# Attention kernel: TensorE loop extended over all groups with padding work and stand-in signals, separate trip counts per engine, and the query cast moved wholly to GpSimd

A Trainium2 kernel in Tile, reviewed for correctness before it was run.

## The reference

~~~python
import numpy as np
def setup_inputs():
    batch, heads, seq, dim = (8, 12, 1024, 64)
    return {'Q': np.random.randn(batch, heads, seq, dim).astype(np.float32), 'K': np.random.randn(batch, heads, seq, dim).astype(np.float32), 'V': np.random.randn(batch, heads, seq, dim).astype(np.float32), 'stride': 64}
def reference(Q: np.ndarray, K: np.ndarray, V: np.ndarray, stride: int) -> np.ndarray:
    batch, heads, seq, dim = Q.shape
    scale = 1.0 / np.sqrt(dim)
    result = np.zeros_like(V)
    for i in range(seq):
        attend_positions = np.arange(0, seq, stride)
        q = Q[:, :, i:i + 1, :].copy()
        k = K[:, :, attend_positions, :].copy()
        v = V[:, :, attend_positions, :].copy()
        scores = np.einsum('bhqd,bhkd->bhqk', q, k) * scale
        weights = np.exp(scores - np.max(scores, axis=-1, keepdims=True))
        weights = weights / (np.sum(weights, axis=-1, keepdims=True) + 1e-10)
        result[:, :, i, :] = np.einsum('bhqk,bhkd->bhqd', weights, v)[:, :, 0, :]
    return result.astype(np.float32)
import numpy as _np_drawn
_drawn = setup_inputs
def setup_inputs():
    _np_drawn.random.seed(228257001)
    return _drawn()
~~~

## The kernel before

This version passed the check below.

~~~python
import dataclasses
import math
from contextlib import ExitStack
import concourse.bass as bass
import concourse.tile as tile
from concourse import bass_utils, mybir
from concourse._compat import with_exitstack
FP32 = mybir.dt.float32
BF16 = mybir.dt.bfloat16
I16 = mybir.dt.int16
I32 = mybir.dt.int32
AF = mybir.ActivationFunctionType
ALU = mybir.AluOpType
def _ap_with(ap: bass.AP, new_ap, extra_offset: int = 0) -> bass.AP:
    return dataclasses.replace(
        ap, ap=[list(p) for p in new_ap], offset=ap.offset + extra_offset
    )
def _copy(nc, out: bass.AP, in_: bass.AP):
    sides = [
        mybir.BassSymbolicTensorAccessPattern(
            ap=side.ap, dtype=side.dtype, bass_ap=side,
            is_dma=True, for_custom_bir_dma=True,
        )
        for side in (in_, out)
    ]
    return nc.sync.add_instruction(
        mybir.InstDMACopy(
            name=nc.get_next_instruction_name(), engine=mybir.EngineType.SP,
            ins=sides[:1], outs=sides[1:], queue="qSPDynamicHW",
            mode="Copy",
        )
    )
class Program:
    ENGINES = ("PE", "DVE", "ACT", "POOL", "SP")
    LOOPS = ("PE", "DVE")
    def __init__(self, nc, tc, period, turns):
        self.nc, self.tc, self.ops = nc, tc, []
        self.period, self.turns = period, turns
        self.writer, self.readers = {}, {}
        self.steady = False
    def op(self, engine, fn, reads=(), writes=(), after=(), lane=None, gate=None, gates=(), turn=None, last=False):
        i = len(self.ops)
        deps, own = set(after), set()
        for k in reads:
            deps.add(self.writer.get(k))
            own.add(self.writer.get(k))
        for k in writes:
            deps.update(self.readers.get(k, ()))
            deps.add(self.writer.get(k))
            own.add(self.writer.get(k))
        deps.discard(None)
        for k in reads:
            self.readers.setdefault(k, []).append(i)
        for k in writes:
            self.writer[k], self.readers[k] = i, []
        steady = self.period * self.turns
        looped = engine in self.LOOPS and turn is not None and 0 <= turn < steady
        self.ops.append(dict(
            engine=engine, fn=fn, lane=lane or engine, deps=deps, own=own, turn=turn,
            gate=gate, gates=gates, last=last, looped=looped, first=not self.steady,
            later=engine in self.LOOPS and turn is not None and turn >= steady,
        ))
        return i
    def plan(self):
        known = {e: {} for e in self.ENGINES}
        before = {e: {} for e in self.ENGINES}
        signals = set()
        carriers = {}
        for i, o in enumerate(self.ops):
            if o["gate"]:
                carriers.setdefault(o["gate"], []).append(i)
        def learn(e, d):
            for k, v in self.ops[d]["done"].items():
                known[e][k] = max(known[e].get(k, -1), v)
        for i, o in enumerate(self.ops):
            e, waits, gate_waits = o["engine"], [], []
            for d in o["gates"]:
                assert d < i and self.ops[d]["gate"], (i, d)
                gate = self.ops[d]["gate"]
                gate_waits.append((gate, carriers[gate].index(d) + 1))
                learn(e, d)
            for d in sorted(o["deps"], reverse=True):
                p = self.ops[d]
                if p["lane"] == e and (e == "PE" or d not in o["own"]):
                    continue
                if known[e].get(p["lane"], -1) >= d:
                    continue
                assert not (o["looped"] or o["later"] or e == "PE"), ("needs more gates", i, e, d, p["lane"])
                while d is not None and self.ops[d]["gate"]:
                    later = (j for j in range(d + 1, i) if self.ops[j]["lane"] == p["lane"])
                    d = next(later, None)
                if d is None:
                    assert p["lane"] == e and o["first"], ("only a gate", i, e, p["gate"])
                    d = self.ops.index(p)
                    gate_waits.append((p["gate"], carriers[p["gate"]].index(d) + 1))
                else:
                    waits.append(d)
                learn(e, d)
            o["waits"], o["gates"] = waits, gate_waits
            signals.update(waits)
            done = dict(known[e])
            if o["lane"] == e:
                for k, v in before[e].items():
                    done[k] = max(done.get(k, -1), v)
                before[e] = done
            done[o["lane"]] = i
            o["done"] = done
        counts = {}
        for i, o in enumerate(self.ops):
            transfer = o["lane"] != o["engine"]
            o["step"] = 16 if transfer else int(i in signals or o["looped"] or o["later"] or o["last"])
            if o["gate"]:
                assert not transfer and i not in signals, (i, o)
                o["step"] = 0
            if o["step"]:
                counts[o["lane"]] = counts.get(o["lane"], 0) + o["step"]
            o["count"] = counts.get(o["lane"], 0)
        return counts, list(carriers)
    def emit(self):
        nc = self.nc
        engines = {
            "PE": nc.tensor, "DVE": nc.vector, "ACT": nc.scalar,
            "POOL": nc.gpsimd, "SP": nc.sync,
        }
        counts, names = self.plan()
        sems = {lane: nc.alloc_semaphore(f"at_{lane}") for lane in counts}
        gates = {name: nc.alloc_semaphore(f"gate_{name}") for name in names}
        taken = {}
        def put(o, back, *args):
            engine = engines[o["engine"]]
            for gate, n in o["gates"]:
                engine.wait_ge(gates[gate], n - back.get(gate, 0))
            for d in o["waits"]:
                p = self.ops[d]
                engine.wait_ge(sems[p["lane"]], p["count"])
            r = o["fn"](*args)
            if o["gate"]:
                r.then_inc(gates[o["gate"]], 1)
            elif o["step"]:
                r.then_inc(sems[o["lane"]], o["step"])
        with self.tc.tile_critical(no_gpsimd_drain=True):
            for e in ("ACT", "DVE", "POOL"):
                engines[e].addr_align(128, max_nops=0)
            for o in self.ops:
                if not (o["looped"] or o["later"]):
                    put(o, {})
            nc.sync.wait_ge(sems["ACT"], counts["ACT"])
            for e in self.LOOPS:
                mine = [o for o in self.ops if o["engine"] == e and o["looped"]]
                turns = [[o for o in mine if o["turn"] // self.period == t] for t in range(self.turns)]
                waited = [[n for o in turn for n in o["gates"]] for turn in turns]
                assert all(
                    [o["gate"] for o in turn] == [o["gate"] for o in turns[0]] and
                    [g for g, _ in w] == [g for g, _ in waited[0]]
                    for turn, w in zip(turns, waited)
                )
                back = {g: m - n for (g, n), (_, m) in zip(waited[0], waited[1])}
                assert all(
                    m - n == t * back[g]
                    for t, w in enumerate(waited) for (g, n), (_, m) in zip(waited[0], w)
                )
                with engines[e].Fori(0, self.turns) as turn:
                    for o in turns[0]:
                        put(o, {}, *([turn * self.period + o["turn"]] if e == "PE" else []))
                    for gate, n in back.items():
                        engines[e].sem_inc(gates[gate], -n)
                for gate, n in back.items():
                    assert gate not in taken
                    taken[gate] = n * self.turns
                for o in self.ops:
                    if o["engine"] == e and o["later"]:
                        put(o, taken, *([o["turn"]] if e == "PE" else []))
        stores = [(sems[lane], n) for lane, n in counts.items() if lane.startswith("out")]
        return stores, [*sems.values(), *gates.values()]
@with_exitstack
def kernel_body(
    ctx: ExitStack,
    tc: tile.TileContext,
    Q: bass.AP,
    K: bass.AP,
    V: bass.AP,
    stride: int,
    out: bass.AP,
):
    nc = tc.nc
    B, H, S, D = Q.shape
    NK = S // stride
    scale = 1.0 / math.sqrt(D)
    P = 128
    HG = 4
    NG = B * H // HG
    NC = NG // 2
    SD = S * D
    HK = HG * NK
    NT = 8
    NU = 16
    PERIOD = 2
    assert B * H == NG * HG and S == 1024 and D == 64 and NK == 16 and NG % PERIOD == 0
    QBUFS = 10
    OBUFS = 8
    AHEAD = 4
    sb = ctx.enter_context(tc.tile_pool(name="sb", bufs=1))
    ps = ctx.enter_context(tc.tile_pool(name="ps", bufs=1, space=bass.MemoryType.PSUM))
    edge = sb.tile([P, 32], FP32, name="edge")
    k_raw = sb.tile([P, NC, D], FP32, name="k_raw")
    v_raw = sb.tile([P, NC, D], FP32, name="v_raw")
    k_bf = sb.tile([P, NC, D], BF16, name="k_bf")
    identity = sb.tile([P, P], BF16, name="identity")
    qn = [sb.tile([P, 32 * D], FP32, name=f"qn{i}") for i in range(QBUFS)]
    qb = [sb.tile([P, 32 * D], BF16, name=f"qb{i}") for i in range(2)]
    out_all = [sb.tile([P, 2, 2, NU, D], FP32, name=f"out_sb{i}") for i in range(OBUFS // 2)]
    out_sb = [out_all[i // 2][:, i % 2] for i in range(OBUFS)]
    qt = [sb.tile([P, 32 * D], BF16, name=f"qt{i}") for i in range(2)]
    low = [sb.tile([P, NT * HG, NK], FP32, name=f"low{i}") for i in range(2)]
    ex = [sb.tile([P, NT * HG, NK], FP32, name=f"ex{i}") for i in range(2)]
    wn = [sb.tile([P, NT * HG, NK], BF16, name=f"wn{i}") for i in range(2)]
    wt_all = sb.tile([P, 2, NT // 2, 2, P], BF16, name="wt_all")
    wt = [wt_all[:, i] for i in range(2)]
    top = sb.tile([P, NT * HG], FP32, name="top")
    total = sb.tile([P, NT * HG], FP32, name="total")
    rec = [sb.tile([P, NT * HG], FP32, name=f"rec{i}") for i in range(2)]
    vm = [sb.tile([P, HG, D], BF16, name=f"vm{i}") for i in range(2)]
    k_t = sb.tile([P, NG, 2, HK], BF16, name="k_t")
    k_r = sb.tile([P, NC, D], BF16, name="k_r")
    v_bf = sb.tile([P, NC, D], BF16, name="v_bf")
    v_rep = sb.tile([P, NC, 2, D], BF16, name="v_rep")
    perm_v = sb.tile([P, 2, 2, 2, 2, NK], BF16, name="perm_v")
    spread = sb.tile([P, P], BF16, name="spread")
    s_sel = sb.tile([P, HG], BF16, name="s_sel")
    mask = sb.tile([P, HG, D], BF16, name="mask")
    sc_ps = [ps.tile([P, 512], FP32, name=f"sc{i}") for i in range(2)]
    wt_ps = [ps.tile([P, 512], FP32, name=f"wt_ps{i}") for i in range(2)]
    o_ps = ps.tile([P, 4, 512], FP32, name="o")
    prog = Program(nc, tc, PERIOD, (NG - 4) // PERIOD)
    op = prog.op
    stored = {}
    did = {}
    def load(g):
        n = 32
        op("SP", lambda: _copy(
            nc, qn[g % QBUFS],
            _ap_with(Q, [[HG * SD // n, n], [1, HG * SD // n]], g * HG * SD),
        ), writes=[f"qn{g % QBUFS}{h}" for h in range(2)], lane=f"q{g % QBUFS}")
    kv_src = [[stride * D, P], [2 * HG * SD, NC], [1, D]]
    def load_rows(name, tile_, src, lane):
        op("SP", lambda: nc.sync.dma_start(tile_, _ap_with(src, kv_src)),
           writes=[name], lane=lane)
    load_rows("k_raw", k_raw, K, f"out{OBUFS - 2}")
    load(0)
    load_rows("v_raw", v_raw, V, f"out{OBUFS - 1}")
    for g in range(1, QBUFS):
        load(g)
    op("POOL", lambda: nc.gpsimd.memset(identity, 0.0), writes=["identity"])
    op("POOL", lambda: nc.gpsimd.affine_select(
        out=identity, in_=identity, compare_op=ALU.not_equal, fill=1.0, base=0,
        pattern=[[-1, P]], channel_multiplier=1,
    ), reads=["identity"], writes=["identity"])
    id_v = identity.rearrange("p (c b a k) -> p c b a k", c=2, b=2, a=2)
    for c in range(2):
        for a in range(2):
            op("POOL", lambda c=c, a=a: nc.gpsimd.tensor_copy(
                out=perm_v[:, c, a],
                in_=id_v[:, c, :, a].unsqueeze(1).to_broadcast([P, 2, 2, NK]),
            ), reads=["identity"], writes=[f"perm{c}{a}"])
    op("POOL", lambda: nc.gpsimd.tensor_copy(
        out=spread.rearrange("p (u q h) -> p u q h", u=2, h=2),
        in_=identity.rearrange("p (u h q) -> p u q h", u=2, h=2),
    ), reads=["identity"], writes=["spread"])
    op("DVE", lambda: nc.vector.memset(k_t, 0.0),
       writes=[f"k_t{m}{c}{s}" for m in range(2) for c in range(2) for s in range(4)])
    op("DVE", lambda: nc.vector.memset(wt_all, 0.0), writes=[f"wt{i}" for i in range(2)])
    op("DVE", lambda: nc.vector.tensor_reduce(
        out=s_sel, in_=identity.rearrange("p (h s k) -> p s h k", h=2, s=4),
        op=ALU.max, axis=mybir.AxisListType.XY,
    ), reads=["identity"], writes=["s_sel"])
    op("POOL", lambda: nc.gpsimd.tensor_copy(
        out=mask, in_=s_sel.unsqueeze(2).to_broadcast([P, 4, D])
    ), reads=["s_sel"], writes=["mask"])
    halves = (slice(0, 4), slice(4, NC))
    def key_rows(m):
        part = halves[m]
        op("ACT", lambda: nc.scalar.copy(k_bf[:, part], k_raw[:, part]),
           reads=["k_raw"], writes=[f"k_bf{m}"])
        op("DVE", lambda: nc.vector.transpose(
            k_r[:, part].rearrange("p n d -> p (n d)").bitcast(I32),
            k_bf[:, part].rearrange("p n d -> p (n d)").bitcast(I32),
        ), reads=[f"k_bf{m}"], writes=[f"k_r{m}"])
    def keys(m, c, s):
        part = halves[m]
        hd = 2 * (s % 2) + s // 2
        src, dst, col = 32 * (2 * c + s % 2), 32 * hd, 32 * (s // 2) + NK * (s % 2)
        e, fn = (
            ("DVE", nc.vector.tensor_copy) if m else
            ("POOL", nc.gpsimd.tensor_copy) if s >= 2 else ("ACT", nc.scalar.copy)
        )
        op(e, lambda: fn(
            k_t[dst : dst + 32, 2 * part.start + c : 2 * part.stop : 2, :, col : col + NK],
            k_r[src : src + 32, part].rearrange(
                "p n (a k f) -> p a n f k", a=2, f=2
            )[:, s // 2],
        ), reads=[f"k_r{m}"] + ["mask", "turn"] * (e == "POOL"),
           writes=[f"k_t{m}{c}{s}"] + ["turn"] * (e == "POOL"))
    def value_rows(n):
        rows = o_ps[:, 2 * n : 2 * n + 2, 0 : NC // 2 * D].rearrange("p c (n d) -> p c n d", d=D)
        def sums():
            for c in range(2):
                r = nc.tensor.matmul(
                    rows[:, c], lhsT=perm_v[:, c].rearrange("p a e b k -> p (a e b k)"),
                    rhs=v_bf[:, 6 * n : 6 * n + 6], start=True, stop=True,
                )
            return r
        i = op("PE", sums, reads=["v_bf"] + [f"perm{c}{a}" for c in range(2) for a in range(2)],
               writes=[f"o{n}"], gates=[did["v_bf"]], gate="scored")
        op("DVE", lambda: nc.vector.tensor_copy(
            out=v_rep[:, 6 * n : 6 * n + 6].rearrange("p n c d -> p c n d"), in_=rows
        ), reads=[f"o{n}"], writes=[f"v_rep{n}"], gates=[i])
    def values(g):
        op("POOL", lambda: nc.gpsimd.tensor_tensor(
            out=vm[g % 2], in0=mask,
            in1=v_rep[:, g // 2, g % 2].unsqueeze(1).to_broadcast([P, HG, D]),
            op=ALU.mult,
        ), reads=["mask", "v_rep0", "v_rep1"], writes=[f"vm{g % 2}"])
    cut = 12
    def cast(g):
        q = qn[g % QBUFS].rearrange("p (h u d) -> p u h d", h=2, u=NU)
        b = qb[g % 2].rearrange("p (u h d) -> p u h d", u=NU, h=2)
        one = op("ACT", lambda: nc.scalar.copy(b[:, cut:], q[:, cut:]),
                 reads=[f"qn{g % QBUFS}1"], writes=[f"qb{g % 2}1"], gate="copied")
        two = op("POOL", lambda: nc.gpsimd.tensor_copy(out=b[:, :cut], in_=q[:, :cut]),
                 reads=[f"qn{g % QBUFS}0"] + ["turn"] * (g < 2),
                 writes=[f"qb{g % 2}0"] + ["turn"] * (g < 2), gate="cast")
        did["cast", g] = [one, two]
    def transpose(g, i=None):
        k_in = {0: "00", 1: "01"}.get(g)
        did["turned", g] = op(
            "DVE", lambda: nc.vector.transpose(qt[g % 2].bitcast(I32), qb[g % 2].bitcast(I32)),
            reads=[f"qb{g % 2}0", f"qb{g % 2}1"] + [f"k_t{k_in}{s}" for s in range(4) if k_in],
            writes=[f"qt{g % 2}"], gate="turned", gates=did["cast", g], turn=i)
    def scores(g, i=None):
        def products(i=None):
            k = g if i is None else i + 2
            q = qt[g % 2]
            sc = sc_ps[g % 2].rearrange("p (b a t k) -> p b t a k", b=NT // 2, a=2, t=2)
            for x in range(NT):
                for f in range(2):
                    r = nc.tensor.matmul(
                        sc[:, x // 2, x % 2], lhsT=q[:, 4 * D * x + f : 4 * D * (x + 1) : 2],
                        rhs=k_t[:, k, f], start=f == 0, stop=f == 1,
                    )
            return r
        did["scored", g] = op(
            "PE", products, reads=[f"qt{g % 2}"] + [f"k_t{int(g >= 8)}{g % 2}{j}" for j in range(4)],
            writes=[f"sc{g % 2}"], gates=[did["turned", g]], gate="scored", turn=i)
    def lowered(g, i=None):
        sc = sc_ps[g % 2].rearrange("p (x k) -> p x k", k=NK)
        maxima = op("DVE", lambda: nc.vector.tensor_reduce(
            out=top, in_=sc, op=ALU.max, axis=mybir.AxisListType.X,
        ), reads=[f"sc{g % 2}"], writes=["top"], gates=[did["scored", g]], gate="own", turn=i)
        op("DVE", lambda: nc.vector.tensor_tensor(
            out=low[g % 2], in0=sc, in1=top.unsqueeze(2).to_broadcast([P, NT * HG, NK]),
            op=ALU.subtract,
        ), reads=[f"sc{g % 2}", "top"], writes=[f"low{g % 2}"], gates=[maxima], turn=i)
    def raised(g):
        did["raised", g] = op("ACT", lambda: nc.scalar.activation(
            out=ex[g % 2], in_=low[g % 2], func=AF.Exp, bias=0.0, scale=scale,
        ), reads=[f"low{g % 2}"], writes=[f"ex{g % 2}"], gate="raised")
    def sums(g, i=None):
        added = op("DVE", lambda: nc.vector.tensor_reduce(
            out=total, in_=ex[g % 2], op=ALU.add, axis=mybir.AxisListType.X,
        ), reads=[f"ex{g % 2}"], writes=["total"], gates=[did["raised", g]], gate="own", turn=i)
        op("DVE", lambda: nc.vector.reciprocal(rec[g % 2], total),
           reads=["total"], writes=[f"rec{g % 2}"], gates=[added], turn=i)
    def weights(g):
        did["weighed", g] = op("POOL", lambda: nc.gpsimd.tensor_tensor(
            out=wn[g % 2], in0=ex[g % 2],
            in1=rec[g % 2].unsqueeze(2).to_broadcast([P, NT * HG, NK]), op=ALU.mult,
        ), reads=[f"ex{g % 2}", f"rec{g % 2}"], writes=[f"wn{g % 2}"], gate="weighed")
    def across(g, i=None):
        def products(i=None):
            w = wn[g % 2].rearrange("p x k -> p (x k)")
            for b in range(NT // 2):
                r = nc.tensor.matmul(
                    wt_ps[g % 2][:, P * b : P * b + P], lhsT=w[:, P * b : P * b + P],
                    rhs=spread, start=True, stop=True,
                )
            return r
        op(
            "PE", products, reads=[f"wn{g % 2}", "spread"], writes=[f"wt_ps{g % 2}"],
            gates=[did["weighed", g]], turn=i)
    def weight_rows(g):
        for a in range(2):
            rows = slice(HK * a, HK * a + HK)
            did["evened", g] = op("ACT", lambda rows=rows: nc.scalar.copy(
                wt[g % 2][rows, :, :, rows],
                wt_ps[g % 2][rows].rearrange("p (b u q) -> p b u q", b=NT // 2, u=2),
            ), reads=[f"wt_ps{g % 2}"], writes=[f"wt{g % 2}{a}"], gate="evened" if a else None)
    def outputs(g, i=None):
        for n in range(2):
            def products(i=None, n=n):
                for b in range(2 * n, 2 * n + 2):
                    o = o_ps[:, b].rearrange("p (t u c) -> p u t c", t=2, u=2)
                    for u in range(2):
                        r = nc.tensor.matmul(
                            o[:, u], lhsT=wt[g % 2][:, b, u],
                            rhs=vm[g % 2].rearrange("p (t c) d -> p t (c d)", t=2),
                            start=True, stop=True,
                        )
                return r
            op("PE", products, reads=[f"wt{g % 2}", f"wt{g % 2}0", f"wt{g % 2}1", f"vm{g % 2}"], writes=[f"o{n}"],
               gates=[] if n else [did["evened", g]], turn=i)
    def evict(g):
        for n in range(2):
            op("ACT", lambda n=n: nc.scalar.copy(
                out_sb[g % OBUFS][:, :, NT * n : NT * n + NT].rearrange("p c u d -> p u c d"),
                o_ps[:, 2 * n : 2 * n + 2].rearrange("p b (u c d) -> p (b u) c d", u=4, c=2),
            ), reads=[f"o{n}"], writes=[f"out{g % OBUFS}{n}"],
               after=[stored[g - OBUFS]] if g >= OBUFS and not n else [],
               last=n == 1 and g + 1 == NG)
    def send(g, n):
        o = out_sb[g % OBUFS]
        return _copy(
            nc,
            _ap_with(out, [[NU * D, P], [2 * SD, 2 * n], [1, NU * D]], g * HG * SD),
            _ap_with(o, [o.ap[0], [1, 1], [1, 32 * n * D]]),
        )
    def store(g, n):
        both = range(g, g + n)
        sent = op("SP", lambda: send(g, n), lane=f"out{g % OBUFS}",
                  reads=[f"out{i % OBUFS}{c}" for i in both for c in range(2)])
        stored.update((i, sent) for i in both)
    key_rows(0)
    key_rows(1)
    for s in range(4):
        keys(0, 0, s)
    for s in range(4):
        keys(1, 0, s)
    cast(0)
    transpose(0)
    for s in range(4):
        keys(0, 1, s)
    for s in range(4):
        keys(1, 1, s)
    scores(0)
    cast(1)
    did["v_bf"] = op("POOL", lambda: nc.gpsimd.tensor_copy(out=v_bf, in_=v_raw),
                     reads=["v_raw"], writes=["v_bf"], gate="weighed")
    lowered(0)
    raised(0)
    transpose(1)
    value_rows(0)
    value_rows(1)
    cast(2)
    prog.steady = True
    for i in range(-1, NG):
        if i >= 0:
            weight_rows(i)
        if i + 3 < NG:
            transpose(i + 3, i)
        if i + AHEAD < NG:
            cast(i + AHEAD)
        if i + 1 < NG:
            sums(i + 1, i)
        if i + 2 < NG:
            scores(i + 2, i)
            lowered(i + 2, i)
        if i + 1 < NG:
            values(i + 1)
            weights(i + 1)
        if i >= 0:
            outputs(i, i)
            evict(i)
        if i + 2 < NG:
            raised(i + 2)
        if i + 1 < NG:
            across(i + 1, i)
        for g in range(QBUFS + (AHEAD + i if i > 0 else i + 1), QBUFS + (AHEAD + i if i >= 0 else 0) + 1):
            if g < NG:
                load(g)
        if 0 <= i < NG - QBUFS - AHEAD or i == NG - 2:
            store(i, 1)
        elif i % 2 and 0 <= i < NG - 2:
            store(i - 1, 2)
    pending, sems = prog.emit()
    with tc.tile_critical(sync_engine=mybir.EngineType.Pool, no_gpsimd_drain=True) as landed:
        for sem, n in pending:
            nc.gpsimd.wait_ge(sem, n)
        nc.clear_and_free_semaphores(sems)
    tc.no_sync_barrier()
    end = send(NG - 1, 1)
    tc.declare_no_dep(end.ins, landed, reason="waits for the older stores alone")
_INS = ['Q', 'K', 'V', 'stride']
_OUTS = [((8, 12, 1024, 64), 'float32')]
_NUMBERS = {'stride': 64}
def kernel(**inputs):
    import numpy as _np
    import concourse.bacc as _bacc
    import concourse.tile as _tile
    from concourse import mybir as _mybir
    from concourse.bass_utils import run_bass_kernel_spmd as _run
    nc = _bacc.Bacc("TRN2", target_bir_lowering=False, num_devices=1)
    arrays, args = {}, []
    for name in _INS:
        if name in _NUMBERS:
            args.append(_NUMBERS[name])
            continue
        a = _np.ascontiguousarray(inputs[name])
        if a.dtype.kind in "iu":
            a = a.astype(_np.int64)
        arrays[f"in_{name}_dram"] = a
        args.append(nc.dram_tensor(f"in_{name}_dram", a.shape, _mybir.dt.from_np(a.dtype), kind="ExternalInput").ap())
    for i, (shape, dtype) in enumerate(_OUTS):
        dt = _mybir.dt.from_np(_np.dtype(dtype))
        args.append(nc.dram_tensor(f"out_{i}_dram", shape, dt, kind="ExternalOutput").ap())
    with _tile.TileContext(nc) as tc:
        kernel_body(tc, *args)
    r = _run(nc, [arrays], core_ids=[0])
    got = tuple(r.results[0][f"out_{i}_dram"] for i in range(len(_OUTS)))
    return got[0]
~~~

## The change

The TensorE loop is to cover all 24 groups in twelve trips, so that no unrolled TensorE tail remains, while the VectorE loop keeps its ten trips. To keep every trip alike, the last turns issue two spare score products against two extra zero groups of `k_t`, plus one spare weight transpose. Stand-in `nop` operations raise the gates that these wait for. The query cast becomes a single GpSimd copy per group, so each transpose waits on one gate.

~~~diff
--- before.py
+++ after.py
@@ -52,9 +52,9 @@
         for k in reads:
             self.readers.setdefault(k, []).append(i)
         for k in writes:
             self.writer[k], self.readers[k] = i, []
-        steady = self.period * self.turns
+        steady = self.period * self.turns.get(engine, 0)
         looped = engine in self.LOOPS and turn is not None and 0 <= turn < steady
         self.ops.append(dict(
             engine=engine, fn=fn, lane=lane or engine, deps=deps, own=own, turn=turn,
             gate=gate, gates=gates, last=last, looped=looped, first=not self.steady,
@@ -146,9 +146,9 @@
                     put(o, {})
             nc.sync.wait_ge(sems["ACT"], counts["ACT"])
             for e in self.LOOPS:
                 mine = [o for o in self.ops if o["engine"] == e and o["looped"]]
-                turns = [[o for o in mine if o["turn"] // self.period == t] for t in range(self.turns)]
+                turns = [[o for o in mine if o["turn"] // self.period == t] for t in range(self.turns[e])]
                 waited = [[n for o in turn for n in o["gates"]] for turn in turns]
                 assert all(
                     [o["gate"] for o in turn] == [o["gate"] for o in turns[0]] and
                     [g for g, _ in w] == [g for g, _ in waited[0]]
@@ -158,16 +158,16 @@
                 assert all(
                     m - n == t * back[g]
                     for t, w in enumerate(waited) for (g, n), (_, m) in zip(waited[0], w)
                 )
-                with engines[e].Fori(0, self.turns) as turn:
+                with engines[e].Fori(0, self.turns[e]) as turn:
                     for o in turns[0]:
                         put(o, {}, *([turn * self.period + o["turn"]] if e == "PE" else []))
                     for gate, n in back.items():
                         engines[e].sem_inc(gates[gate], -n)
                 for gate, n in back.items():
                     assert gate not in taken
-                    taken[gate] = n * self.turns
+                    taken[gate] = n * self.turns[e]
                 for o in self.ops:
                     if o["engine"] == e and o["later"]:
                         put(o, taken, *([o["turn"]] if e == "PE" else []))
         stores = [(sems[lane], n) for lane, n in counts.items() if lane.startswith("out")]
@@ -219,9 +219,9 @@
     top = sb.tile([P, NT * HG], FP32, name="top")
     total = sb.tile([P, NT * HG], FP32, name="total")
     rec = [sb.tile([P, NT * HG], FP32, name=f"rec{i}") for i in range(2)]
     vm = [sb.tile([P, HG, D], BF16, name=f"vm{i}") for i in range(2)]
-    k_t = sb.tile([P, NG, 2, HK], BF16, name="k_t")
+    k_t = sb.tile([P, NG + 2, 2, HK], BF16, name="k_t")
     k_r = sb.tile([P, NC, D], BF16, name="k_r")
     v_bf = sb.tile([P, NC, D], BF16, name="v_bf")
     v_rep = sb.tile([P, NC, 2, D], BF16, name="v_rep")
     perm_v = sb.tile([P, 2, 2, 2, 2, NK], BF16, name="perm_v")
@@ -230,18 +230,18 @@
     mask = sb.tile([P, HG, D], BF16, name="mask")
     sc_ps = [ps.tile([P, 512], FP32, name=f"sc{i}") for i in range(2)]
     wt_ps = [ps.tile([P, 512], FP32, name=f"wt_ps{i}") for i in range(2)]
     o_ps = ps.tile([P, 4, 512], FP32, name="o")
-    prog = Program(nc, tc, PERIOD, (NG - 4) // PERIOD)
+    prog = Program(nc, tc, PERIOD, {"PE": NG // PERIOD, "DVE": (NG - 4) // PERIOD})
     op = prog.op
     stored = {}
     did = {}
     def load(g):
         n = 32
         op("SP", lambda: _copy(
             nc, qn[g % QBUFS],
             _ap_with(Q, [[HG * SD // n, n], [1, HG * SD // n]], g * HG * SD),
-        ), writes=[f"qn{g % QBUFS}{h}" for h in range(2)], lane=f"q{g % QBUFS}")
+        ), writes=[f"qn{g % QBUFS}"], lane=f"q{g % QBUFS}")
     kv_src = [[stride * D, P], [2 * HG * SD, NC], [1, D]]
     def load_rows(name, tile_, src, lane):
         op("SP", lambda: nc.sync.dma_start(tile_, _ap_with(src, kv_src)),
            writes=[name], lane=lane)
@@ -319,24 +319,20 @@
             out=vm[g % 2], in0=mask,
             in1=v_rep[:, g // 2, g % 2].unsqueeze(1).to_broadcast([P, HG, D]),
             op=ALU.mult,
         ), reads=["mask", "v_rep0", "v_rep1"], writes=[f"vm{g % 2}"])
-    cut = 12
     def cast(g):
         q = qn[g % QBUFS].rearrange("p (h u d) -> p u h d", h=2, u=NU)
         b = qb[g % 2].rearrange("p (u h d) -> p u h d", u=NU, h=2)
-        one = op("ACT", lambda: nc.scalar.copy(b[:, cut:], q[:, cut:]),
-                 reads=[f"qn{g % QBUFS}1"], writes=[f"qb{g % 2}1"], gate="copied")
-        two = op("POOL", lambda: nc.gpsimd.tensor_copy(out=b[:, :cut], in_=q[:, :cut]),
-                 reads=[f"qn{g % QBUFS}0"] + ["turn"] * (g < 2),
-                 writes=[f"qb{g % 2}0"] + ["turn"] * (g < 2), gate="cast")
-        did["cast", g] = [one, two]
+        did["cast", g] = op("POOL", lambda: nc.gpsimd.tensor_copy(out=b, in_=q),
+                            reads=[f"qn{g % QBUFS}"] + ["turn"] * (g < 2),
+                            writes=[f"qb{g % 2}"] + ["turn"] * (g < 2), gate="cast")
     def transpose(g, i=None):
         k_in = {0: "00", 1: "01"}.get(g)
         did["turned", g] = op(
             "DVE", lambda: nc.vector.transpose(qt[g % 2].bitcast(I32), qb[g % 2].bitcast(I32)),
-            reads=[f"qb{g % 2}0", f"qb{g % 2}1"] + [f"k_t{k_in}{s}" for s in range(4) if k_in],
-            writes=[f"qt{g % 2}"], gate="turned", gates=did["cast", g], turn=i)
+            reads=[f"qb{g % 2}"] + [f"k_t{k_in}{s}" for s in range(4) if k_in],
+            writes=[f"qt{g % 2}"], gate="turned", gates=[did["cast", g]], turn=i)
     def scores(g, i=None):
         def products(i=None):
             k = g if i is None else i + 2
             q = qt[g % 2]
@@ -348,9 +344,9 @@
                         rhs=k_t[:, k, f], start=f == 0, stop=f == 1,
                     )
             return r
         did["scored", g] = op(
-            "PE", products, reads=[f"qt{g % 2}"] + [f"k_t{int(g >= 8)}{g % 2}{j}" for j in range(4)],
+            "PE", products, reads=[f"qt{g % 2}"] + [f"k_t{int(min(g, NG - 1) >= 8)}{g % 2}{j}" for j in range(4)],
             writes=[f"sc{g % 2}"], gates=[did["turned", g]], gate="scored", turn=i)
     def lowered(g, i=None):
         sc = sc_ps[g % 2].rearrange("p (x k) -> p x k", k=NK)
         maxima = op("DVE", lambda: nc.vector.tensor_reduce(
@@ -459,21 +455,24 @@
         if i + AHEAD < NG:
             cast(i + AHEAD)
         if i + 1 < NG:
             sums(i + 1, i)
+        if i + 2 >= NG:
+            did["turned", i + 2] = op("DVE", lambda: nc.vector.nop(), gate="turned", turn=i)
+        scores(i + 2, i)
         if i + 2 < NG:
-            scores(i + 2, i)
             lowered(i + 2, i)
         if i + 1 < NG:
             values(i + 1)
             weights(i + 1)
+        else:
+            did["weighed", i + 1] = op("POOL", lambda: nc.gpsimd.nop(), gate="weighed")
         if i >= 0:
             outputs(i, i)
             evict(i)
         if i + 2 < NG:
             raised(i + 2)
-        if i + 1 < NG:
-            across(i + 1, i)
+        across(i + 1, i)
         for g in range(QBUFS + (AHEAD + i if i > 0 else i + 1), QBUFS + (AHEAD + i if i >= 0 else 0) + 1):
             if g < NG:
                 load(g)
         if 0 <= i < NG - QBUFS - AHEAD or i == NG - 2:
~~~

## The check

The check is the build for the chip, then a run in the instruction-level simulator with its race detector on. The run must end, and the outputs must be finite and agree with the reference within bounds. The ways it can end:

A. it passes
B. a data race: two accesses to the same memory (SBUF, PSUM or DRAM) that nothing orders, a PSUM bank conflict among them
C. a semaphore race: a wait that different increments can meet, or an increment or clear that is not ordered with a wait and can change what the wait sees
D. deadlock or hang: instructions wait on each other for ever, whether the build finds the cycle, the simulator stops, or the run times out
E. NaN or inf turns up in an output or on the way
F. wrong values: finite, but they differ from the reference by more than the check allows
G. a read of memory that was never written or still holds another tile's data, or an access out of bounds
H. the build refuses the kernel: no space, an operand or instruction that the hardware rules do not allow, or a check of the builder such as low-precision accumulation
I. the chip stops the program with an error

## The review, before the run

**Trip counts and planner.** NG is 24, so PE runs 12 trips and DVE runs 10. Each PE turn has the same list: `scores` waits `turned`, the first `outputs` waits `evened`, `across` waits `weighed`.
- Absolute counts are g+1 for `turned`, i+1 for `evened`, and g+2 for `weighed` because `v_bf` takes the first.
- `across(24)` therefore waits for 26, which is 4 + 11·2. `scores(25)` waits for 26 on `turned`, also 4 + 11·2. The assertions on `back` hold.
- PE and DVE decrement disjoint gates.

**Cast on one engine.** `qn`, `qb` and their keys are renamed consistently.
- `transpose` needs `cast` for `qb`. It knows the old `qt` reader from `lowered`, which waits on `scored`.
- The lost `copied` gate gave DVE knowledge of ACT. DVE still gets this from `raised`, and the first two transposes may take plain ACT waits for `k_t`.
- `load` takes its reuse wait from the next ungated POOL operation. Safe.

**Padding reads and writes.** `k = i + 2` reaches 25 and `k_t` now has 26 groups. The memset covers all of it, so the reads are initialised.
- `scores(24)` overwrites `sc0`, last read by `lowered(22)`. DVE passes the `raised(22)` wait before the nop, and `raised(22)` waits for that read to finish. `scores(25)` is covered likewise by `raised(23)`.
- `across(24)` overwrites `wt_ps0`, whose reader `weight_rows(22)` precedes `outputs(22)` through `evened`. Safe.
- SBUF grows by 512 bytes per partition, which fits.

**DVE stand-ins.** The nop for `turned` 25 comes after the wait for `raised(23)`. That chain passes `scored(23)`, hence `transpose(23)` has completed. No earlier `turned` increment can still be pending. Safe.

**POOL stand-in.** `did["weighed", i + 1] = op("POOL", lambda: nc.gpsimd.nop(), gate="weighed")` is the doubtful one.
- It has no reads, writes or gates, so the planner emits no wait. The POOL stream ends with `weights(23)`, which increments `weighed` to 25, then the nop, which increments it to 26.
- The PSUM page of the Trainium skill says a nop is a sequencer instruction. It waits only for earlier engine instructions to be dispatched, so its increment is no completion signal.
- With 24 increments landed (`v_bf` and `weights(0..22)`), the nop may supply the 25th while `weights(23)` still writes `wn[1]`.
- The `across(23)` wait, 25 in absolute count, can thus be met by either increment. PE may then read `wn[1]` early.
- The planner's `done` record treats the nop like an in-order engine operation, so its assertions cannot see this.
- The window is real. `weights(23)` is 512 two-input elements per partition, and at about 2.6 cycles each it runs about 1.1 µs. PE needs its result at that point.

**The end of the PE stream.** The old version ended PE with `outputs(23)`, upstream of the last `evict`. `nc.sync.wait_ge(sems["ACT"], counts["ACT"])` therefore joined all PE work.
- Now `across(24)`, its `at_PE` increment, its `weighed` wait and three `engines[e].sem_inc(gates[gate], -n)` follow `outputs(23)`. No wait consumes them.
- `nc.clear_and_free_semaphores(sems)` on GpSimd waits only for `out` stores, the newest being group 22.
- Unless leaving the critical section joins PE, the clear is unordered with those decrements. The explicit SP wait suggests the author did not rely on such a join.

**Deadlock.** `scores(24)` waits for DVE after `sums(23)`, which needs `raised(23)` and `scored(23)` from turn 21. `outputs(22)` is not in that chain. The Pool nop waits for nothing. No cycle.

**Numerics.** The true groups' arithmetic is unchanged apart from which engine casts. The padding products are never evicted.

**Least trust:** the unordered Pool nop on `weighed`. The unjoined PE tail against the semaphore clear comes next.

A 23%, B 13%, C 55%, D 2%, E 1%, F 2%, G 1%, H 3%, I 0%.

Forecast: C

## The result

The version failed with a semaphore race.

~~~text
SemaphoreRace: Pool (I-677) increments semaphore 125:gate_weighed from 3 to 4 and is not ordered after PE (I-746)'s wait for it >= 4, which can be met by Pool (I-651) (incremented it to 4) and also by this update: on hardware the wait may pass after either.
~~~

## The repair

A later version passed the same check. Against the failing version:

~~~diff
--- before.py
+++ after.py
@@ -465,7 +465,7 @@
             values(i + 1)
             weights(i + 1)
         else:
-            did["weighed", i + 1] = op("POOL", lambda: nc.gpsimd.nop(), gate="weighed")
+            did["weighed", i + 1] = op("ACT", lambda: nc.scalar.nop(), gate="weighed")
         if i >= 0:
             outputs(i, i)
             evict(i)
~~~

## Why

**The line.** In the last turn, i = 23, the change adds `did["weighed", i + 1] = op("POOL", lambda: nc.gpsimd.nop(), gate="weighed")`. It has no reads, writes or gates, so `plan()` finds no dependency and emits no wait for it. Its only place is in Pool's stream, behind `weights(23)`.

**The counts.** In absolute terms, `v_bf` raises `weighed` to 1, `weights(g)` raises it to g+2, and the nop raises it to 26. Each PE trip waits for 3 and then 4, then subtracts 2. Counting trips from 0, trip t's wait for 4 stands for count 2t+4, which belongs to `across(2t+2)`. In trip 10 that is count 24, raised by `weights(22)` for `across(22)`. The nop's 26 is 4 again after eleven subtractions.

**The names.** Emission order identifies the two Pool instructions. PE and late DVE operations are emitted afterwards, so only ACT, POOL and SP work lies between `weights(22)` and the nop:
- 2 in `evict(21)`, 1 in `raised(23)`, 1 in `store(20, 2)`
- 2 in `weight_rows(22)`, then `values(23)` and `weights(23)`
- 2 in `evict(22)`, 1 in `store(22, 1)`, 2 in `weight_rows(23)`, then the nop

That is 14 instructions. The planner's rules give 12 waits among them, so 26 in all, which equals 677 − 651. This assumes that each wait takes one name. I-651 is then `weights(22)`, I-677 is the nop, and I-746 is the loop body's only `weighed` wait for 4, at trip 10.

**The missing order.** A real `weights(g + 2)` writes `wn{g % 2}`, which `across(g)` reads. The planner therefore orders it after `across(g)`, hence after that wait. That is why each reuse of the value 4 was safe before.

The nop writes nothing. The last PE work known to Pool before it is `outputs(21)`, through the wait of `values(23)` on `vm1`. On PE, `outputs(21)` comes before `across(22)`. Nothing therefore places the nop after the wait in trip 10. In the simulated run PE had already subtracted, so the value went from 3 to 4, but no edge enforced that.

**The repair.** One line moves the nop to ACT. There it follows `weight_rows(23)`, whose first copy reads `wt_ps1` and so makes ACT wait for `across(23)`. On PE, `across(23)` comes after the wait in trip 10 and after its own wait for `weights(23)`. The 26th increment can now come only after all 25 others have landed and been waited for, and only `across(24)` is left to use it.

This is a cure, not a silencing. In program order `put` issues that wait, `engine.wait_ge`, ahead of the copies and the nop, so in the check the nop is behind it. The count is unchanged, because `carriers["weighed"]` still has 26 entries. No cycle arises, since `across(23)` precedes `across(24)` on PE.

**Not involved.** The larger `k_t`, the single cast, the per-engine trip counts and the DVE nops all stay in the version that passes. The DVE nops are ordered by existing waits: before the nop for `turned` 25, DVE has waited for `scored(23)`. The PE tail against `clear_and_free_semaphores` also stays, and the check did not object to it.

**Not settled.** Whether keeping the nop on Pool with an explicit wait for `across(23)` would pass was not run.

## On a chip

It could do harm. The Trainium skill's PSUM page says that a nop runs on the sequencer, which waits only for earlier instructions to be dispatched. The increment could then stand in for that of `weights(23)`, or less likely `weights(22)`, while it is still writing `wn`, and PE would read unfinished weights. This rests on that page and on the missing wait in the code; no chip run is shown, nor which hardware instruction `nc.gpsimd.nop()` becomes.

## The review in hindsight

The review was right in letter and line. The deciding step was "It has no reads, writes or gates, so the planner emits no wait", joined to the absolute counts of 25 and 26. It also separated the DVE stand-ins correctly by following their wait back to `scored(23)`.

The pair it chose is not the one the tool reports: "The `across(23)` wait, 25 in absolute count, can thus be met by either increment." The tool names a wait for 4, which is count 24, `across(22)` in trip 10. The review assumed that all 24 earlier increments had landed, and argued from a nop overtaking an unfinished instruction.

The reported pair follows from a question it did not put to this gate: after the loop subtracts 2, which earlier wait for the same value must the new increment follow, and by what dependency? For a real `weights(24)` that would be the reuse of `wn0`; the nop has none.

Its second suspicion, the PE tail against the semaphore clear, remains in the version that passed.

## What to carry to other kernels

When a stand-in replaces an instruction that raises a semaphore, list the waits the original got from its operands: without reads and writes the stand-in loses them, although the counts still agree. In a loop that subtracts from a semaphore each trip, the same value is reached again and again, so each increment that reaches it and could also meet the previous wait for it must be ordered after that wait. Check that the engine issuing the stand-in has already waited for that consumer and, directly or through it, for the earlier increments of the semaphore that the new one could stand in for, as ACT had here through `across(23)`, and do not take a nop's increment as a sign that earlier work on its engine has completed unless that engine has waited for that work or drained.
